# A change to a kernel

A Trainium2 kernel in raw Bass. Each change is traced through the code before it is run; then its result is given, and at the end why.

## The inputs

From the reference program:

~~~python
D_MODEL = 1024
BATCH = 1
SEQ = 512
DEPTH = 1
CHUNK = 64
HEAD_DIM = 64
N_HEADS_SB = 8
N_HEADS_CA = 8
D_SB = N_HEADS_SB * HEAD_DIM
D_CA = N_HEADS_CA * HEAD_DIM
D_MIX = D_SB + D_CA
QUERY_BLOCK = 128
LEFT_CHUNKS = 8
BAND = (LEFT_CHUNKS + 1) * CHUNK
REL_CLIP = 128
N_GROUPS = 4
EXPERTS_PER_GROUP = 8
TOP_K = 2
D_EXPERT = 256
LN_EPS = 1e-5
DEEPNORM_ALPHA = (2.0 * DEPTH) ** 0.25
DEEPNORM_BETA = (8.0 * DEPTH) ** -0.25
kernel_name = "hybrid_stickbreak_chunkrel_hmoe_deepnorm"
_drawn_inputs = setup_inputs
def setup_inputs(seed: int = 0) -> dict:
    key = jax.random.key(seed)
    ks = jax.random.split(key, 16)
    f32 = jnp.float32
    d = D_MODEL
    x = jax.random.normal(ks[0], (BATCH, SEQ, d), f32)
    w_in = jax.random.normal(ks[1], (DEPTH, d, 3 * D_SB + 3 * D_CA), f32) * d ** -0.5
    col_scale = jnp.concatenate([
        jnp.ones((2 * D_SB,), f32), jnp.full((D_SB,), DEEPNORM_BETA, f32),
        jnp.ones((2 * D_CA,), f32), jnp.full((D_CA,), DEEPNORM_BETA, f32)])
    w_in = w_in * col_scale
    w_out = jax.random.normal(ks[2], (DEPTH, D_MIX, d), f32) * D_MIX ** -0.5 * DEEPNORM_BETA
    rel_bias = jax.random.normal(ks[3], (DEPTH, N_HEADS_CA, 2 * REL_CLIP + 1), f32) * 0.1
    ln1_g = 1.0 + 0.01 * jax.random.normal(ks[4], (DEPTH, d), f32)
    ln1_b = 0.01 * jax.random.normal(ks[5], (DEPTH, d), f32)
    w_group = jax.random.normal(ks[6], (DEPTH, d, N_GROUPS), f32) * d ** -0.5
    b_group = 0.01 * jax.random.normal(ks[7], (DEPTH, N_GROUPS), f32)
    w_expert = jax.random.normal(ks[8], (DEPTH, N_GROUPS, d, EXPERTS_PER_GROUP), f32) * d ** -0.5
    b_expert = 0.01 * jax.random.normal(ks[9], (DEPTH, N_GROUPS, EXPERTS_PER_GROUP), f32)
    eshape = (DEPTH, N_GROUPS, EXPERTS_PER_GROUP)
    w_gate = jax.random.normal(ks[10], eshape + (d, D_EXPERT), f32) * d ** -0.5
    w_up = jax.random.normal(ks[11], eshape + (d, D_EXPERT), f32) * d ** -0.5 * DEEPNORM_BETA
    w_down = jax.random.normal(ks[12], eshape + (D_EXPERT, d), f32) * D_EXPERT ** -0.5 * DEEPNORM_BETA
    ln2_g = 1.0 + 0.01 * jax.random.normal(ks[13], (DEPTH, d), f32)
    ln2_b = 0.01 * jax.random.normal(ks[14], (DEPTH, d), f32)
    return {"x": x, "w_in": w_in, "w_out": w_out, "rel_bias": rel_bias,
            "ln1_g": ln1_g, "ln1_b": ln1_b, "w_group": w_group, "b_group": b_group,
            "w_expert": w_expert, "b_expert": b_expert, "w_gate": w_gate, "w_up": w_up,
            "w_down": w_down, "ln2_g": ln2_g, "ln2_b": ln2_b}
def setup_inputs(seed=0):
    import zlib
    import numpy as np
    out = dict(_drawn_inputs(seed))
    spreads = {}
    factors = {'rel_bias': 8.0,
     'ln1_g': 4.53,
     'ln1_b': 4.153,
     'b_group': 8.0,
     'b_expert': 8.0,
     'ln2_g': 5.481,
     'ln2_b': 5.744}
    for name, (base, spread) in spreads.items():
        noise = np.random.default_rng([zlib.crc32(name.encode()), seed]).standard_normal(out[name].shape)
        drawn = base * np.exp(spread * noise) if base else spread * noise
        out[name] = __import__('jax').numpy.asarray(drawn.astype(out[name].dtype))
    for name, factor in factors.items():
        out[name] = (out[name] * factor).astype(out[name].dtype)
    return out
~~~

## The kernel

This version passes the check below. Parts that the changes do not touch are left out, as marked.

~~~python
from contextlib import ExitStack
import concourse.bass as bass
from concourse import mybir
F32 = mybir.dt.float32
F32R = mybir.dt.float32r
BF16 = mybir.dt.bfloat16
I32 = mybir.dt.int32
ALU = mybir.AluOpType
ACT = mybir.ActivationFunctionType
AX = mybir.AxisListType
P = 128
NEG = -1e30
# ... lines 13 to 16 left out
def build(nc, x, w_in, w_out, rel_bias, ln1_g, ln1_b, w_group, b_group, w_expert, b_expert,
          w_gate, w_up, w_down, ln2_g, ln2_b, out):
    DEPTH, D, _ = w_in.shape
    S = x.shape[1]
    T = S // P
    KD = D // P
# ... lines 23 to 26 left out
    HEADS_CA = rel_bias.shape[1]
    REL = rel_bias.shape[2]
    CLIP = REL // 2
    G = w_group.shape[2]
    EG = w_expert.shape[3]
    E = G * EG
    F = w_gate.shape[4]
    FB = F // P
    ALPHA = (2.0 * DEPTH) ** 0.25
    SCALE = DH ** -0.5
    SLOTS = 64
# ... lines 38 to 52 left out
    with ExitStack() as ctx:
        base = (nc.sbuf_base + 63) // 64 * 64
        top = [base]
        def at(name, shape, dt, offset):
            return nc.alloc_sbuf_tensor_at(name, shape, dt, offset=offset)
# ... lines 58 to 61 left out
            return (n + 31) // 32 * 32
        def sb(name, shape, dt=F32):
            t = at(name, shape, dt, top[0])
            top[0] += size(shape, dt)
            return t
        def sem(name):
            return ctx.enter_context(nc.semaphore(name))
        hx = sb("hx", [P, T, D])
        gain_off = top[0]
        gain = sb("gain", [P, D])
# ... lines 72 to 77 stand in the diff
        nmean = sb("nmean", [P, 2 * T])
        row_sq = sb("row_sq", [P, 2 * T])
        std = sb("std", [P, 2 * T])
        rstd = sb("rstd", [P, 2 * T])
# ... lines 82 to 87 stand in the diff
        idx_get = sb("idx_get", [SLOTS, XES], I32)
        idx_put = sb("idx_put", [SLOTS, 2], I32)
        iota_i = sb("iota_i", [P, SLOTS], I32)
        iota_f = sb("iota_f", [P, SLOTS])
        iota_big = sb("iota_big", [P, EG])
        before = sb("before", [P, P], BF16)
        ones = sb("ones", [P, P], BF16)
        ids_i = sb("ids_i", [P, 2, T, 2], I32)
        ids_f = sb("ids_f", [P, 2, T, 2])
        ids_at = sb("ids_at", [P, 2 * T, 2, E])
        logit = sb("logit", [P, T, G + E])
        gmax = sb("gmax", [P, T])
        gdif = sb("gdif", [P, T, G])
        gexp = sb("gexp", [P, T, G])
# ... lines 102 to 106 left out
        gone = sb("gone", [P, T, G])
        picked = sb("picked", [P, T, G, EG])
# ... lines 109 to 120 left out
        ranked = at("ranked", [P, 2, T, E], F32, y_rows_off)
# ... lines 122 to 129 left out
        arena = (top[0] + 63) // 64 * 64
        top[0] = arena
# ... lines 132 to 134 left out
        bias = sb("bias", [P, HEADS_CA, S])
# ... lines 136 to 146 left out
        mask_off = top[0]
        yT_hi = sb("yT_hi", [P, KD, S], F32R)
        yT_lo = sb("yT_lo", [P, KD, S], F32R)
        arena_end = top[0]
        causal_off = top[0]
        causal = sb("causal", [P, S])
        at_rank = at("at_rank", [P, 2 * T, SLOTS], F32, causal_off)
        line = at("line", [HEADS_CA, LINE], F32, mask_off)
        rb = at("rb", [HEADS_CA, REL], F32, mask_off + 4096)
        assert top[0] <= nc.sbuf_usable_end, (top[0], nc.sbuf_usable_end)
        SLOT = (2 * KD * F + FB * D) * 4
        gate_w, up_w, down_w = [], [], []
        for r in range(RING):
            o = arena + r * SLOT
            gate_w.append(at(f"gate_w{r}", [P, KD, F], F32, o))
            up_w.append(at(f"up_w{r}", [P, KD, F], F32, o + KD * F * 4))
            down_w.append(at(f"down_w{r}", [P, FB, D], F32, o + 2 * KD * F * 4))
        last_slot = arena + (RING - 1) * SLOT
        gain2 = at("gain2", [P, D], F32, last_slot)
        shift2 = at("shift2", [P, D], F32, last_slot + D * 4)
        xe_off = arena + RING * SLOT
        xe = at("xe", [SLOTS, XES, D], F32, xe_off)
        top[0] = xe_off + XES * D * 4
        silu_g = sb("silu_g", [P, 2, F])
        hid = sb("hid", [SLOTS, 2, F])
        hidT = sb("hidT", [P, 2, FB, SLOTS])
        assert top[0] <= nc.sbuf_usable_end
        hT = at("hT", [P, KD, S], F32, arena_end - KD * S * 4)
        first_y = at("first_y", [P, T, D], F32, arena)
        second_y = at("second_y", [P, T, D], F32, arena + T * D * 4)
        bank = ctx.enter_context(nc.psum_tensor("bank", [P, 8, 512], F32))
        SC = bank[:, 0:2, :]
        TR = [bank[:, 2, :], bank[:, 3, :]]
        PQ, PK = bank[:, 4, :], bank[:, 5, :]
        PV = bank[:, 6, :]
        YT = bank[:, 7, :]
        XE = bank[:, 6, :].rearrange("p (c s) -> p c s", c=KD)
        GATE = [bank[0:SLOTS, 4 + i, 0:F] for i in range(2)]
        UP = [bank[SLOTS:2 * SLOTS, 4 + i, 0:F] for i in range(2)]
        HT = [bank[:, 2 + i, 0:FB * SLOTS].rearrange("p (b s) -> p b s", b=FB) for i in range(2)]
        DN = [[bank[j * SLOTS:(j + 1) * SLOTS, i, :] for j in range(2)] for i in range(2)]
# ... lines 188 to 201 left out
        s_abs = sem("s_abs"); s_exp = sem("s_exp"); s_ln = sem("s_ln"); s_relu = sem("s_relu")
        s_scan = sem("s_scan"); s_wlog = sem("s_wlog")
        s_p = sem("s_p")
        s_mx = sem("s_mx"); s_nmx = sem("s_nmx"); s_inv = sem("s_inv")
        s_tr = [sem("s_tr0"), sem("s_tr1")]
        s_wT = [sem("s_wT0"), sem("s_wT1")]
        s_pv = [sem("s_pv0"), sem("s_pv1")]
        s_y = sem("s_y"); s_yt = sem("s_yt"); s_yTh = sem("s_yTh"); s_yTl = sem("s_yTl")
        s_mix = sem("s_mix")
# ... lines 211 to 216 stand in the diff
        s_onehot = sem("s_onehot"); s_rank = sem("s_rank"); s_passes = sem("s_passes")
        s_slots = sem("s_slots"); s_empty = sem("s_empty"); s_lower = sem("s_lower"); s_slotted = sem("s_slotted"); s_idx = sem("s_idx")
        s_xe0 = sem("s_xe0")
        s_gate_w = [sem(f"s_gate_w{r}") for r in range(RING)]
        s_up_w = [sem(f"s_up_w{r}") for r in range(RING)]
        s_down_w = [sem(f"s_down_w{r}") for r in range(RING)]
        s_gidx = sem("s_gidx"); s_pidx = sem("s_pidx")
        s_get = [sem(f"s_get{a}") for a in range(XES)]
        s_xeT = sem("s_xeT"); s_xeTs = sem("s_xeTs")
# ... lines 226 to 230 left out
        s_scaled = sem("s_scaled")
# ... lines 232 to 252 left out
        def _(sp):
            for t in range(T):
                sp.dma_start(hx[:, t, :], x_v[:, t, :]).then_inc(s_x[t], 16)
# ... lines 256 to 259 left out
            for n in range(CHUNKS_V):
# ... lines 261 to 266 left out
                if n == 4:
                    sp.wait_ge(s_line, 2)
                    sp.dma_start(line_dram, line[:, :].unsqueeze(1).broadcast_to([HEADS_CA, P, LINE])).then_inc(s_line_out, 16)
                if n == 6:
                    sp.wait_ge(s_line_out, 16)
                    sp.dma_start(bias[:, :, :], bass.AP(line_dram.tensor, P - 1, [[LINE - 1, P], [P * LINE, HEADS_CA], [1, S]])
                                 ).then_inc(s_bias, 16)
            for first_col, first_pair, pairs in ((0, 0, PAIRS_SB), (3 * D_SB, PAIRS_SB, PAIRS - PAIRS_SB)):
                with sp.Fori(0, pairs) as i:
                    for j in range(2):
                        chunk_free(FIRST_QK + 2 * first_pair + j + 2 * i)
                        sp.nop(nofuse=True)
                        src = w_in_v[:, :, ds(first_col + (1 - j) * D_SB + P * i, P)]
                        sp.dma_start(raw[:, j, :].rearrange("p (c m) -> p c m", c=KD), src).then_inc(s_raw[j], 16)
# ... lines 281 to 286 stand in the diff
                        sp.dma_start(w_route[:, :, 0:G], w_group[0].rearrange("(p c) g -> p c g", p=P)
                                     ).then_inc(s_rw, 16)
                        for g in range(G):
                            sp.dma_start(w_route[:, :, G + g * EG:G + (g + 1) * EG],
                                         w_expert[0, g].rearrange("(p c) e -> p c e", p=P)).then_inc(s_rw, 16)
            def expert_matrix(r, e, which):
                one = slice(e, e + 1) if isinstance(e, int) else ds(e, 1)
                if which == 0:
                    sp.dma_start(gate_w[r][:, :, :].rearrange("p c f -> p (c f)"),
# ... lines 296 to 319 left out
            for t in range(T):
                sp.wait_ge(s_h, t + 1)
                sp.dma_start(h_v[:, t, :], hx[:, t, :]).then_inc(s_hst, 16)
# ... lines 323 to 343 left out
            sp.dma_start(gain2[:, :], everywhere(ln2_g[0], D)).then_inc(s_vec2, 16)
            sp.dma_start(shift2[:, :], everywhere(ln2_b[0], D)).then_inc(s_vec2, 16)
            sp.wait_ge(s_passes, 1)
            n_passes = sp.value_load(passes_i[0:1, 0:1], min_val=0, max_val=S // SLOTS)
# ... lines 348 to 359 left out
            for t in range(T):
                if t < T - 1:
                    sp.wait_ge(s_h, T + t + 1)
                else:
                    sp.wait_ge(s_last, 1)
                sp.dma_start(out_v[:, t, :], hx[:, t, :]).then_inc(s_out, 16)
            sp.wait_ge(s_out, 16 * T)
        @block.gpsimd
        def _(pool):
            pool.memset(ident[:, :], 0.0).then_inc(s_ident, 1)
            pool.wait_ge(s_ident, 1)
            pool.affine_select(out=ident[:, :], in_=ident[:, :], compare_op=ALU.not_equal, fill=1.0, base=0,
                               pattern=[[-1, P]], channel_multiplier=1).then_inc(s_ident, 1)
            pool.memset(causal[:, :], 0.0).then_inc(s_mask, 1)
            pool.wait_ge(s_mask, 1)
# ... lines 375 to 380 stand in the diff
            pool.memset(eps[:, :], LN_EPS).then_inc(s_const, 1)
            pool.wait_ge(s_const, 5)
            pool.affine_select(out=before[:, :], in_=ones[:, :], compare_op=ALU.is_gt, fill=0.0, base=0,
                               pattern=[[1, P]], channel_multiplier=-1).then_inc(s_const, 1)
            def low_part(n, slot):
                pool.wait_ge(s_hi, n + 1)
                nc.gpsimd.tensor_tensor(w_lo[:, slot, :], raw[:, slot, :], w_hi[:, slot, :].bitcast(F32),
                                        ALU.subtract).then_inc(s_lo, 1)
            for n in range(FIRST_QK + 4):
# ... lines 390 to 395 left out
                pool.nop(nofuse=True)
                nc.gpsimd.tensor_scalar(R[:, :, 0:W[b]], Z[:, b % 2, :, 0:W[b]], 0.0, None,
                                        ALU.max).then_inc(s_relu, 1)
            with pool.Fori(0, PAIRS_SB) as i:
                relu(i, 0)
                relu(i, 1)
                low_part(FIRST_QK + 4 + 2 * i, 0)
                relu(i, 2)
                relu(i, 3)
# ... lines 405 to 417 stand in the diff
            pool.wait_ge(s_idx, 1)
            pool.wait_ge(s_xe0, 1)
            def get(a, n, e):
                nc.gpsimd.tensor_copy(idx_get[:, a:a + 1], idx_all[:, 0, ds(e, 1)]).then_inc(s_gidx, 1)
                pool.wait_ge(s_gidx, n + 1)
                pool.nop(nofuse=True)
                pool.indirect_dma_start(
                    out=xe[:, a, :], out_offset=None, in_=h_dram,
                    in_offset=bass.IndirectOffsetOnAxis(ap=idx_get[:, a:a + 1], axis=0), bounds_check=S - 1,
                    oob_is_err=False).then_inc(s_get[a], 16)
            def put(q, n, e):
# ... lines 429 to 433 left out
                pool.indirect_dma_start(
                    out=y_dram, out_offset=bass.IndirectOffsetOnAxis(ap=idx_put[:, q:q + 1], axis=0),
                    in_=y_rows[0:SLOTS, q, :], in_offset=None, bounds_check=2 * S - 1,
# ... lines 437 to 461 left out
            n_passes = pool.value_load(passes_i[0:1, 0:1], min_val=0, max_val=S // SLOTS)
# ... lines 463 to 465 left out
                    pool.nop(nofuse=True)
                    with pool.Fori(0, E) as e:
                        n = E * ps + e
                        get(0, n, e)
                        put(0, n, e)
                        pool.wait_ge(s_put[0], 16 * n + (16 - 8 * E))
                        pool.nop(nofuse=True)
            with pool.Else():
                pool.nop(nofuse=True)
# ... lines 475 to 481 stand in the diff
            act.sem_inc(s_wlog, CREDIT_WLOG)
            act.sem_inc(s_scan, CREDIT_SCAN)
            for h in range(2):
                act.sem_inc(s_tr[h], CREDIT_TR)
                act.sem_inc(s_wT[h], CREDIT_WT)
                act.sem_inc(s_pv[h], CREDIT_PV)
            act.sem_inc(s_y, 1)
            act.sem_inc(s_z, CREDIT_Z)
            act.sem_inc(s_yt, 1)
            act.sem_inc(s_yTl, 1)
            def high_part(n, slot, use, used=None):
# ... lines 493 to 496 left out
                nc.scalar.activation(w_hi[:, slot, :], raw[:, slot, :], ACT.Copy).then_inc(s_hi, 1)
            def turned_x(c):
                act.wait_ge(s_xT, c + 1)
                nc.scalar.activation(xT_hi[:, c, :], bank[:, c, :], ACT.Copy).then_inc(s_xTh, 1)
# ... lines 501 to 511 left out
            for b in (4, 0, 2, 6):
                nc.scalar.activation(values[:, b % 4, (b // 4) * D_SB:(b // 4 + 1) * D_SB], bank[:, b, :],
                                     ACT.Copy).then_inc(s_vout_a, 1)
                if b == 4:
                    high_part(FIRST_QK + 1, 1, FIRST_QK // 2, (s_vused, CHUNKS_V))
            def k_high(i):
# ... lines 518 to 520 left out
                for h in range(2):
                    for half in range(2):
                        ins = nc.scalar.activation(k_hi[half * DH:(half + 1) * DH, h, :],
                                                   PK[h * DH:(h + 1) * DH, :], ACT.Copy)
                    ins.then_inc(s_khi, 1)
            def q_high(i):
                act.wait_ge(s_pq, i + 1)
                for h in range(2):
                    own = slice(h * DH, (h + 1) * DH)
                    ins = nc.scalar.activation(q_both[own, h, :], PQ[own, :], ACT.Copy, scale=SCALE)
# ... lines 531 to 535 left out
            def weights_out(i, o, h=0):
# ... lines 537 to 539 left out
                nc.scalar.activation(wT[:, h, 0:W[b]], TR[h][:, 0:W[b]], ACT.Copy).then_inc(s_wT[h], 1)
            def softplus(i, o):
# ... lines 542 to 547 left out
                nc.scalar.activation(l, l, ACT.Exp, scale=-1.0).then_inc(s_exp, 1)
                act.wait_ge(s_exp, u + 1)
                nc.scalar.activation(l, l, ACT.Ln, bias=1.0).then_inc(s_ln, 1)
# ... lines 551 to 555 left out
            def soft_weights(i, o):
                b, u = ORDER[o], unit(i, o)
                act.wait_ge(s_nmx, u - UNITS * PAIRS_SB + 1)
                for h in range(2):
                    z = Z[:, b % 2, h, 0:W[b]]
                    ins = nc.scalar.activation(z, z, ACT.Exp, bias=nnear[:, b % 2, h:h + 1],
# ... lines 562 to 594 left out
                pair(i, STICK, STICK)
            pair(PAIRS_SB, SOFT, STICK)
            with act.Fori(PAIRS_SB + 1, PAIRS - 1) as i:
                pair(i, SOFT, SOFT)
            pair(PAIRS - 1, SOFT, SOFT)
            weights_out(PAIRS - 1, 2)
            soft_weights(PAIRS - 1, 3)
            weights_out(PAIRS - 1, 3)
            for n in range(FIRST_OUT + 2, CHUNKS):
                high_part(n, n % 2, n // 2, (s_oused, n - 1 - FIRST_OUT))
# ... lines 605 to 616 stand in the diff
                nc.scalar.activation(std[:, n:n + 1], row_sq[:, n:n + 1], ACT.Sqrt, bias=eps[:, 0:1], scale=1.0 / D
                                     ).then_inc(s_sqrt, 1)
            def centre_and_root(first):
                for n in range(first, first + T):
                    centre(n)
                    root(n)
            centre_and_root(0)
            for t in range(T):
                act.wait_ge(s_hT, t + 1)
                nc.scalar.activation(hT[:, 0:KD // 2, t * P:(t + 1) * P],
                                     bank[:, 2 * t, :].rearrange("p (c s) -> p c s", c=KD // 2), ACT.Copy
                                     ).then_inc(s_hTe_act, 1)
            act.wait_ge(s_route, 3)
# ... lines 630 to 639 stand in the diff
                    act.wait_ge(s_prod, n - 1)
                nc.scalar.activation(silu_g[SLOTS:2 * SLOTS, q, :], GATE[q], ACT.Silu).then_inc(s_silu, 1)
            def first_half_out(q, n, put_uses):
                act.wait_ge(s_dn, n + 1)
                if not isinstance(n, int) or n >= 2:
                    act.wait_ge(s_put[q], 16 * put_uses)
                nc.scalar.activation(y_rows[0:SLOTS, q, 0:D // 2], DN[q][0], ACT.Copy).then_inc(s_ya, 1)
            def step(n, q, put_uses, more=True):
# ... lines 648 to 654 stand in the diff
            with act.Fori(1, EXPERT_ROUNDS) as rd:
                for r in range(RING):
                    step(rd * RING + r, r % 2, rd * (RING // 2) + r // 2)
            for n in range(RING * EXPERT_ROUNDS, E):
                step(n, n % 2, n // 2, more=n + 1 < E)
            act.wait_ge(s_passes, 1)
            n_passes = act.value_load(passes_i[0:1, 0:1], min_val=0, max_val=S // SLOTS)
            with act.If(n_passes > 1):
                with act.Fori(1, n_passes) as ps:
                    with act.Fori(0, E) as e:
# ... lines 665 to 671 left out
        def _(dve):
# ... lines 673 to 677 left out
            for c in range(KD):
                dve.wait_ge(s_xTh, c + 1)
                nc.vector.tensor_tensor(xT_lo[:, c, :], bank[:, c, :], xT_hi[:, c, :].bitcast(F32),
                                        ALU.subtract).then_inc(s_xTl, 1)
            dve.wait_ge(s_bias, 16)
            nc.vector.memset(bias[0:P // 2, :, S - P // 2:], NEG).then_inc(s_bmask, 1)
# ... lines 684 to 686 left out
            nc.vector.tensor_scalar(iota_big[:, :], iota_f[:, 0:EG], BIG, None, ALU.add).then_inc(s_bmask, 1)
# ... lines 688 to 690 left out
            for b in (5, 1, 3, 7):
                nc.vector.tensor_copy(values[:, b % 4, (b // 4) * D_SB:(b // 4 + 1) * D_SB], bank[:, b, :]
                                      ).then_inc(s_vout_d, 1)
            def q_out(i):
                dve.wait_ge(s_qhi, i + 1)
                for h in range(2):
                    own, other = slice(h * DH, (h + 1) * DH), slice((1 - h) * DH, (2 - h) * DH)
                    ins = nc.vector.scalar_tensor_tensor(out=q_both[other, h, :], in0=PQ[own, :], scalar=SCALE,
                                                         in1=q_both[own, h, :].bitcast(F32), op0=ALU.mult,
# ... lines 700 to 718 left out
            def masked(i, o):
# ... lines 720 to 722 left out
                nc.vector.tensor_tensor(Z[:, b % 2, :, 0:W[b]], SC[:, :, 0:W[b]],
                                        causal[:, S - W[b]:].unsqueeze(1).broadcast_to([P, 2, W[b]]),
                                        ALU.add).then_inc(s_z, 1)
            def later_sum(i, o):
# ... lines 727 to 729 left out
                for h in range(2):
                    l, r = L[:, b % 2, h, 0:W[b]][:, ::-1], R[:, h, 0:W[b]][:, ::-1]
                    ins = nc.vector.tensor_tensor_scan(l, l, r, 0.0, ALU.add, ALU.add)
# ... lines 733 to 736 left out
            def y_out(i, kind):
# ... lines 738 to 742 left out
                else:
                    dve.wait_ge(s_inv, unit(i + 1, 0) - first_u)
                    nc.vector.tensor_tensor(y_pair[:, :, :].rearrange("p t (h d) -> p t h d", h=2),
                                            PV.rearrange("p (t h d) -> p t h d", t=T, h=2),
                                            pinv[:, :, :].unsqueeze(3).broadcast_to([P, T, 2, DH]),
                                            ALU.mult).then_inc(s_y, 1)
            def pair_out(i):
                dve.wait_ge(s_yt, i + 2)
                nc.vector.tensor_scalar(yT_hi[:, ds(i, 1), :].rearrange("p c s -> p (c s)"), YT, 1.0, None,
                                        ALU.mult).then_inc(s_yTh, 1)
# ... lines 753 to 759 left out
            def biased(i, o):
# ... lines 761 to 763 left out
                heads = bias[:, ds(2 * i - 2 * PAIRS_SB, 2), S - W[b]:]
                nc.vector.tensor_tensor(Z[:, b % 2, :, 0:W[b]], SC[:, :, 0:W[b]], heads, ALU.add).then_inc(s_z, 1)
            def maximum(i, o):
                b, u = ORDER[o], unit(i, o)
                dve.wait_ge(s_z, u + 1 + CREDIT_Z)
                nc.vector.tensor_reduce(near[:, b % 2, :], Z[:, b % 2, :, 0:W[b]], AX.X, ALU.max).then_inc(s_mx, 1)
                dve.wait_ge(s_mx, u - first_u + 1)
                nc.vector.tensor_scalar(nnear[:, b % 2, :], near[:, b % 2, :], -1.0, None, ALU.mult
                                        ).then_inc(s_nmx, 1)
            def inverse(i, o):
# ... lines 774 to 777 left out
                nc.vector.reciprocal(pinv[:, b, :], psumd[:, b % 2, :]).then_inc(s_inv, 1)
# ... lines 779 to 823 left out
            with dve.Fori(PAIRS_SB + 1, PAIRS - 1) as i:
                pair(i, SOFT, SOFT)
            pair(PAIRS - 1, SOFT, SOFT)
            weights_out(PAIRS - 1, 2)
            inverse(PAIRS - 1, 3)
            weights_out(PAIRS - 1, 3)
            y_out(PAIRS - 1, SOFT)
            pair_out(PAIRS - 1)
            def mean(n):
# ... lines 833 to 846 stand in the diff
                                               in1=bank[:, 2 * t:2 * t + 2, :].rearrange("p b n -> p (b n)"),
                                               op0=ALU.mult, op1=ALU.add, accum_out=row_sum[:, t:t + 1]
# ... lines 849 to 863 stand in the diff
            def then(ins):
                steps[0] += 1
                ins.then_inc(s_route, 1)
                dve.wait_ge(s_route, steps[0])
            def across(a, n):
                return a.unsqueeze(2).broadcast_to([P, T, n])
            def iota(n):
                return iota_f[:, 0:n].unsqueeze(1).broadcast_to([P, T, n])
            def first_max(values_, best, index, n):
                then(nc.vector.tensor_tensor(same[:, :, 0:n], values_, across(best, n), ALU.is_equal))
                then(nc.vector.scalar_tensor_tensor(
# ... lines 875 to 882 stand in the diff
            glog = logit[:, :, 0:G]
            then(nc.vector.tensor_reduce(gmax[:, :], glog, AX.X, ALU.max))
            then(nc.vector.tensor_tensor(gdif[:, :, :], glog, across(gmax[:, :], G), ALU.subtract))
            first_max(glog, gmax[:, :], gidx[:, :], G)
            then(nc.vector.tensor_tensor(gone[:, :, :], iota(G), across(gidx[:, :], G), ALU.is_equal))
            then(nc.vector.tensor_tensor(picked[:, :, :, :],
                                         logit[:, :, G:].rearrange("p t (g e) -> p t g e", g=G),
                                         gone[:, :, :].unsqueeze(3).broadcast_to([P, T, G, EG]), ALU.mult))
            then(nc.vector.tensor_reduce(elog[:, :, :], picked[:, :, :, :].rearrange("p t g e -> p t e g"),
                                         AX.X, ALU.add))
            then(nc.vector.tensor_reduce(emax[:, 0, :], elog[:, :, :], AX.X, ALU.max))
            first_max(elog[:, :, :], emax[:, 0, :], eidx[:, 0, :], EG)
            then(nc.vector.tensor_tensor(eone[:, :, :], iota(EG), across(eidx[:, 0, :], EG), ALU.is_equal))
            then(nc.vector.scalar_tensor_tensor(out=elog[:, :, :], in0=eone[:, :, :], scalar=NEG, in1=elog[:, :, :],
                                                op0=ALU.mult, op1=ALU.add))
            then(nc.vector.tensor_reduce(emax[:, 1, :], elog[:, :, :], AX.X, ALU.max))
            first_max(elog[:, :, :], emax[:, 1, :], eidx[:, 1, :], EG)
            nc.vector.tensor_tensor(edif[:, :], emax[:, 1, :], emax[:, 0, :], ALU.subtract).then_inc(s_eexp, 1)
            then(nc.vector.scalar_tensor_tensor(
                out=expert[:, :, :], in0=gidx[:, :].unsqueeze(1).broadcast_to([P, 2, T]), scalar=float(EG),
                in1=eidx[:, :, :], op0=ALU.mult, op1=ALU.add))
# ... lines 904 to 906 left out
            nc.vector.tensor_tensor(chosen_b[:, :, :], chosen[:, 0, :, :], chosen[:, 1, :, :], ALU.add
                                    ).then_inc(s_onehot, 1)
            then(nc.vector.tensor_tensor(
                ids_at[:, :, :, :],
                chosen[:, :, :, :].rearrange("p k t e -> p (k t) e").unsqueeze(2).broadcast_to([P, 2 * T, 2, E]),
                ids_f[:, :, :, :].rearrange("p k t c -> p (k t) c").unsqueeze(3).broadcast_to([P, 2 * T, 2, E]),
                ALU.mult))
            dve.wait_ge(s_rank, 1)
            RK = bank[:, 1, 0:T * E].rearrange("p (t e) -> p t e", t=T)
            for k in range(2):
                ins = nc.vector.tensor_tensor(ranked[:, k, :, :], chosen[:, k, :, :], RK, ALU.mult)
            then(ins)
            then(nc.vector.tensor_reduce(rank[:, :, :], ranked[:, :, :, :], AX.X, ALU.add))
            def fill_slots(ps):
                nc.vector.tensor_tensor(
                    at_rank[:, :, :], iota_f[:, :].unsqueeze(1).broadcast_to([P, 2 * T, SLOTS]),
                    rank[:, :, :].rearrange("p k t -> p (k t)").unsqueeze(2).broadcast_to([P, 2 * T, SLOTS]),
                    ALU.is_equal).then_inc(s_slots, 1)
                dve.wait_ge(s_slotted, ps + 1)
                found = bank[0:SLOTS, 7, 0:2 * E].rearrange("p (c e) -> p c e", c=2)
                nc.vector.tensor_scalar(empty[:, :, :], found, 0.0, float(FAR), ALU.is_equal, ALU.mult
                                        ).then_inc(s_empty, 1)
                dve.wait_ge(s_empty, ps + 1)
                nc.vector.scalar_tensor_tensor(out=idx_all[:, :, :], in0=found, scalar=-1.0, in1=empty[:, :, :],
                                               op0=ALU.add, op1=ALU.add).then_inc(s_idx, 1)
            fill_slots(0)
            then(nc.vector.tensor_reduce(count_f[:, :], bank[:, 2, 0:E], AX.X, ALU.max))
            then(nc.vector.tensor_scalar(count_i[:, :], count_f[:, :], float(SLOTS - 1), None, ALU.add))
            nc.vector.tensor_single_scalar(passes_i[:, :], count_i[:, :], SLOTS.bit_length() - 1,
                                           ALU.logical_shift_right).then_inc(s_passes, 1)
            dve.wait_ge(s_gexp, 1)
            then(nc.vector.tensor_reduce(gsum[:, :], gexp[:, :, :], AX.X, ALU.add))
            then(nc.vector.reciprocal(gprob[:, :], gsum[:, :]))
            dve.wait_ge(s_eexp, 2)
            then(nc.vector.tensor_scalar(esum[:, :], eexp[:, :], 1.0, None, ALU.add))
            then(nc.vector.reciprocal(einv[:, :], esum[:, :]))
            then(nc.vector.tensor_tensor(gate[:, 0, :], einv[:, :], gprob[:, :], ALU.mult))
            then(nc.vector.tensor_tensor(gate[:, 1, :], eexp[:, :], gate[:, 0, :], ALU.mult))
# ... lines 945 to 951 stand in the diff
            def product(q, n):
                dve.wait_ge(s_silu, n + 1)
                if not isinstance(n, int) or n >= 2:
                    dve.wait_ge(s_hidT, n - 1)
                nc.vector.tensor_tensor(hid[:, q, :], silu_g[SLOTS:2 * SLOTS, q, :], UP[q], ALU.mult
                                        ).then_inc(s_prod, 1)
            def turned_out(q, n):
                dve.wait_ge(s_hidT, n + 1)
                if not isinstance(n, int) or n >= 2:
                    dve.wait_ge(s_dn, n - 1)
                nc.vector.tensor_copy(hidT[:, q, :, :], HT[q]).then_inc(s_hid, 1)
            def second_half_out(q, n, put_uses):
# ... lines 964 to 966 left out
                nc.vector.tensor_copy(y_rows[0:SLOTS, q, D // 2:], DN[q][1]).then_inc(s_yd, 1)
            def expert_step(n, q, put_uses, left=2):
                if left >= 2:
                    step(q, n + 2)
                if left >= 1:
                    product(1 - q, n + 1)
                second_half_out(q, n, put_uses)
                if left >= 1:
                    turned_out(1 - q, n + 1)
            step(0, 0)
# ... lines 977 to 984 stand in the diff
            for n in range(RING * EXPERT_ROUNDS, E):
                expert_step(n, n % 2, n // 2, left=E - 1 - n)
            n_passes = dve.value_load(passes_i[0:1, 0:1], min_val=0, max_val=S // SLOTS)
            with dve.If(n_passes > 1):
                with dve.Fori(1, n_passes) as ps:
                    dve.wait_ge(s_put[0], 16 * E * ps + (-8 * E))
                    dve.wait_ge(s_put[1], 16 * (E // 2))
                    nc.vector.tensor_scalar(rank[:, :, :], rank[:, :, :], float(-SLOTS), None, ALU.add
                                            ).then_inc(s_lower, 1)
                    dve.wait_ge(s_lower, ps)
                    fill_slots(ps)
                    with dve.Fori(0, E) as e:
                        n = E * ps + e
                        step(0, n)
                        product(0, n)
                        turned_out(0, n)
                        second_half_out(0, n, n + (-E // 2))
            with dve.Else():
# ... lines 1003 to 1008 stand in the diff
                                               in1=hx[:, t, :], op0=ALU.mult, op1=ALU.add).then_inc(s_res1, 1)
            add_first(0)
            for t in range(T):
                n = T + t
                dve.wait_ge(s_res1, t + 1)
                nc.vector.scalar_tensor_tensor(out=hx[:, t, :], in0=second_y[:, t, :], scalar=gate[:, 1, t:t + 1],
                                               in1=hx[:, t, :], op0=ALU.mult, op1=ALU.add,
                                               accum_out=row_sum[:, n:n + 1]).then_inc(s_res, 1)
                mean(n)
# ... lines 1018 to 1026 stand in the diff
            pe.wait_ge(s_ident, 2)
            for c in range(KD):
                for t in range(T):
                    if c == 0:
                        pe.wait_ge(s_x[t], 16)
                    mm = nc.tensor.transpose(bank[:, c, t * P:(t + 1) * P], hx[:, t, c * P:(c + 1) * P], ident[:, :])
                mm.then_inc(s_xT, 1)
            def split_products(dst, a_hi, a_lo, b_hi, b_lo, start, stop):
                nc.tensor.matmul(dst, a_hi, b_hi, start=start, stop=False)
                nc.tensor.matmul(dst, a_lo, b_hi, start=False, stop=False)
                return nc.tensor.matmul(dst, a_hi, b_lo, start=False, stop=stop)
            for c in range(KD):
                pe.wait_ge(s_lo, c + 1)
                for g in range(2):
                    for t in range(T):
# ... lines 1042 to 1045 left out
                        mm = split_products(bank[:, 4 * g + t, :], xT_hi[:, c, a], xT_lo[:, c, a],
# ... lines 1047 to 1112 left out
            def out_products(t, c):
                for j in range(2):
                    a = slice(t * P, (t + 1) * P)
                    n = slice(j * 512, (j + 1) * 512)
                    mm = split_products(bank[:, 2 * t + j, :], yT_hi[:, c, a], yT_lo[:, c, a],
# ... lines 1118 to 1181 left out
                    mm.then_inc(s_oused, 1)
            def turn_h(t):
                pe.wait_ge(s_h, t + 1)
                for c in range(KD):
                    mm = nc.tensor.transpose(bank[:, 2 * t + c // 4, c % 4 * P:(c % 4 + 1) * P], hx[:, t, c::KD],
                                             ident[:, :])
                mm.then_inc(s_hT, 1)
            def route(t):
                pe.wait_ge(s_hTe_act, t + 1)
# ... lines 1191 to 1201 stand in the diff
            pe.wait_ge(s_const, 6)
            for t in range(T):
                for j in range(t + 1):
                    nc.tensor.matmul(bank[:, 1, t * E:(t + 1) * E], before[:, :] if j == t else ones[:, :],
                                     chosen_b[:, j, :], start=(j == 0), stop=(j == t))
            for t in range(T):
                mm = nc.tensor.matmul(bank[:, 2, 0:E], ones[:, :], chosen_b[:, t, :], start=(t == 0),
                                      stop=(t == T - 1))
            mm.then_inc(s_rank, 1)
            def slots(ps):
                pe.wait_ge(s_slots, ps + 1)
                for j in range(2 * T):
                    mm = nc.tensor.matmul(bank[0:SLOTS, 7, 0:2 * E], at_rank[:, j, :],
# ... lines 1215 to 1218 left out
            def turn_x(a, n, use):
                pe.wait_ge(s_get[a], 16 * use + 16)
                if not isinstance(n, int) or n > 0:
                    pe.wait_ge(s_xeTs, n)
                    pe.nop(nofuse=True)
                for c in range(KD):
                    mm = nc.tensor.transpose(XE[:, c, :], xe[:, a, c::KD], ident[0:SLOTS, 0:SLOTS])
                mm.then_inc(s_xeT, 1)
            def gate_up(q, n, r, use):
                pe.wait_ge(s_gate_w[r], 16 * use + 16)
                pe.wait_ge(s_up_w[r], 16 * use + 16)
                pe.wait_ge(s_xeTs, n + 1)
                if not isinstance(n, int) or n >= 2:
                    pe.wait_ge(s_prod, n - 1)
                for c in range(KD):
                    nc.tensor.matmul(GATE[q], xeT[:, q, c, :], gate_w[r][:, c, :], start=(c == 0), stop=(c == KD - 1))
                    mm = nc.tensor.matmul(UP[q], xeT[:, q, c, :], up_w[r][:, c, :], start=(c == 0),
                                          stop=(c == KD - 1))
                mm.then_inc(s_gu, 1)
            def turn_hidden(q, n):
# ... lines 1239 to 1242 left out
                for b in range(FB):
                    mm = nc.tensor.transpose(HT[q][:, b, :], hid[:, q, b * P:(b + 1) * P], ident[0:SLOTS, 0:SLOTS])
# ... lines 1245 to 1276 left out
            n_passes = pe.value_load(passes_i[0:1, 0:1], min_val=0, max_val=S // SLOTS)
# ... lines 1278 to 1288 left out
_INS = ["x", "w_in", "w_out", "rel_bias", "ln1_g", "ln1_b", "w_group", "b_group", "w_expert", "b_expert",
# ... lines 1290 to 1303 left out
~~~

## The check

Each version is built for the chip and then run in the instruction-level simulator with its race detector on. The run must end, and the outputs must be finite and agree with the reference within bounds. A version can fail by a data race, a semaphore race, a deadlock, NaN or inf, wrong values, a read of memory that it has not written, or a refusal by the build. The simulator fills memory that was never written with NaN and refuses most reads of bytes that still belong to an earlier tile.

## Change 1, to the kernel above

~~~diff
--- before.py
+++ after.py
@@ -72,6 +72,10 @@
         shift = sb("shift", [P, D])
         w_route = sb("w_route", [P, KD, G + E])
         b_route = sb("b_route", [P, G + E])
+        w_gained = sb("w_gained", [P, KD, G + E])
+        shift_dot = sb("shift_dot", [P, G + E])
+        gain_T = sb("gain_T", [P, KD])
+        shift_T = sb("shift_T", [P, KD])
         ident = sb("ident", [P, P])
         eps = sb("eps", [P, 1])
         row_sum = sb("row_sum", [P, 2 * T])
@@ -82,6 +86,8 @@
         y_rows_off = top[0]
         y_rows = sb("y_rows", [P, 2, D])
         squares = at("squares", [P, 2, D], F32, y_rows_off)
+        shifted_w = at("shifted_w", [P, KD, G + E], F32, top[0])
+        ones_f = at("ones_f", [P, P], F32, top[0] + 2048)
         xeT = sb("xeT", [P, 2, KD, SLOTS])
         idx_all = sb("idx_all", [SLOTS, 2, E], I32)
         empty = sb("empty", [SLOTS, 2, E])
@@ -211,6 +217,7 @@
         s_vec = sem("s_vec"); s_vec2 = sem("s_vec2")
         s_res = sem("s_res"); s_mean = sem("s_mean"); s_centred = sem("s_centred"); s_sq = sem("s_sq")
         s_sqrt = sem("s_sqrt"); s_rstd = sem("s_rstd"); s_gain = sem("s_gain"); s_h = sem("s_h")
+        s_gained = sem("s_gained"); s_dot = sem("s_dot"); s_broute = sem("s_broute"); s_xg = sem("s_xg"); s_norm2 = sem("s_norm2"); s_alpha = sem("s_alpha")
         s_hst = sem("s_hst"); s_hT = sem("s_hT"); s_hTe_act = sem("s_hTe_act"); s_hTe_dve = sem("s_hTe_dve"); s_logit = sem("s_logit")
         s_rw = sem("s_rw"); s_last = sem("s_last")
         s_route = sem("s_route"); s_gexp = sem("s_gexp"); s_eexp = sem("s_eexp")
@@ -281,6 +288,8 @@
                 if first_pair == 0:
                     sp.dma_start(gain[:, :], everywhere(ln1_g[0], D)).then_inc(s_vec, 16)
                     sp.dma_start(shift[:, :], everywhere(ln1_b[0], D)).then_inc(s_vec, 16)
+                    sp.dma_start(gain_T[:, :], ln1_g[0].rearrange("(p c) -> p c", p=P)).then_inc(s_rw, 16)
+                    sp.dma_start(shift_T[:, :], ln1_b[0].rearrange("(p c) -> p c", p=P)).then_inc(s_rw, 16)
                     sp.dma_start(b_route[:, 0:G], everywhere(b_group[0], G)).then_inc(s_rw, 16)
                     sp.dma_start(b_route[:, G:], everywhere(b_expert[0], E)).then_inc(s_rw, 16)
                     with nc.allow_non_contiguous_dma(reason="router weights, once, short rows"):
@@ -375,6 +384,7 @@
             pool.affine_select(out=causal[:, (T - 1) * P:], in_=causal[:, (T - 1) * P:], compare_op=ALU.is_gt,
                                fill=NEG, base=0, pattern=[[-1, P]], channel_multiplier=1).then_inc(s_mask, 1)
             pool.memset(ones[:, :], 1.0).then_inc(s_const, 1)
+            pool.memset(ones_f[:, :], 1.0).then_inc(s_dot, 1)
             pool.iota(iota_i[:, :], pattern=[[1, SLOTS]], base=0, channel_multiplier=0).then_inc(s_const, 1)
             pool.iota(ids_i[:, :, :, 0], pattern=[[0, 2], [P, T]], base=1, channel_multiplier=1).then_inc(s_const, 1)
             pool.iota(ids_i[:, :, :, 1], pattern=[[S, 2], [P, T]], base=1, channel_multiplier=1).then_inc(s_const, 1)
@@ -405,13 +415,6 @@
                 low_part(FIRST_QK + 5 + 2 * i, 1)
             for n in range(FIRST_QK + 4 + 2 * PAIRS_SB, CHUNKS):
                 low_part(n, n % 2)
-            def shifted(n, vector=shift):
-                t = n % T
-                pool.wait_ge(s_gain, n + 1)
-                nc.gpsimd.tensor_tensor(hx[:, t, :], hx[:, t, :], vector[:, :], ALU.add).then_inc(s_h, 1)
-            pool.wait_ge(s_vec, 32)
-            for n in range(T):
-                shifted(n)
             pool.wait_ge(s_logit, T)
             pool.memset(xe[:, :, :], 0.0).then_inc(s_xe0, 1)
             pool.wait_ge(s_hst, 16 * T)
@@ -475,7 +478,9 @@
             pool.sem_inc(s_all, 1)
             pool.wait_ge(s_vec2, 32)
             for n in range(T, 2 * T - 1):
-                shifted(n, shift2)
+                t = n % T
+                pool.wait_ge(s_gain, t + 1)
+                nc.gpsimd.tensor_tensor(hx[:, t, :], hx[:, t, :], shift2[:, :], ALU.add).then_inc(s_h, 1)
         @block.scalar
         def _(act):
             nc.scalar.preload_act_table_set("natural_log_exp_and_others")
@@ -605,12 +610,9 @@
             def centre(n):
                 t = n % T
                 act.wait_ge(s_mean, n + 1)
-                nc.scalar.activation(hx[:, t, :], hx[:, t, :], ACT.Identity, bias=nmean[:, n:n + 1]
-                                     ).then_inc(s_centred, 1)
-                act.wait_ge(s_centred, n + 1)
                 if n % T >= 2:
                     act.wait_ge(s_sq, n - 1)
-                nc.scalar.activation(squares[:, t % 2, :], hx[:, t, :], ACT.Square,
+                nc.scalar.activation(squares[:, t % 2, :], hx[:, t, :], ACT.Square, bias=nmean[:, n:n + 1],
                                      accum_out=row_sq[:, n:n + 1]).then_inc(s_sq, 1)
             def root(n):
                 act.wait_ge(s_sq, n + 1)
@@ -630,10 +632,6 @@
             nc.scalar.activation(gexp[:, :, :], gdif[:, :, :], ACT.Exp).then_inc(s_gexp, 1)
             act.wait_ge(s_eexp, 1)
             nc.scalar.activation(eexp[:, :], edif[:, :], ACT.Exp).then_inc(s_eexp, 1)
-            act.wait_ge(s_hst, 16 * T)
-            act.wait_ge(s_hT, T)
-            for t in range(T):
-                nc.scalar.activation(hx[:, t, :], hx[:, t, :], ACT.Copy, scale=ALPHA).then_inc(s_scaled, 1)
             def silu(q, n):
                 act.wait_ge(s_gu, n + 1)
                 if not isinstance(n, int) or n >= 2:
@@ -648,7 +646,6 @@
                 if more:
                     silu(1 - q, n + 1)
                 first_half_out(q, n, put_uses)
-            act.wait_ge(s_scaled, T)
             silu(0, 0)
             for n in range(RING):
                 step(n, n % 2, n // 2)
@@ -833,14 +830,24 @@
                 dve.wait_ge(s_res, n + 1)
                 nc.vector.tensor_scalar(nmean[:, n:n + 1], row_sum[:, n:n + 1], -1.0 / D, None, ALU.mult
                                         ).then_inc(s_mean, 1)
-            def scaled(n, vector=gain):
-                t = n % T
+            def reciprocal(n):
                 dve.wait_ge(s_sqrt, n + 1)
                 nc.vector.reciprocal(rstd[:, n:n + 1], std[:, n:n + 1]).then_inc(s_rstd, 1)
                 dve.wait_ge(s_rstd, n + 1)
-                nc.vector.scalar_tensor_tensor(out=hx[:, t, :], in0=hx[:, t, :], scalar=rstd[:, n:n + 1],
-                                               in1=vector[:, :], op0=ALU.mult, op1=ALU.mult).then_inc(s_gain, 1)
-            dve.wait_ge(s_vec, 32)
+            def normalised(t):
+                reciprocal(t)
+                nc.vector.tensor_scalar(hx[:, t, :], hx[:, t, :], nmean[:, t:t + 1], rstd[:, t:t + 1],
+                                        ALU.add, ALU.mult).then_inc(s_h, 1)
+            dve.wait_ge(s_rw, 16 * (5 + G))
+            nc.vector.tensor_tensor(w_gained[:, :, :], w_route[:, :, :],
+                                    gain_T[:, :].unsqueeze(2).broadcast_to([P, KD, G + E]), ALU.mult
+                                    ).then_inc(s_gained, 1)
+            nc.vector.tensor_tensor(shifted_w[:, :, :], w_route[:, :, :],
+                                    shift_T[:, :].unsqueeze(2).broadcast_to([P, KD, G + E]), ALU.mult
+                                    ).then_inc(s_gained, 1)
+            dve.wait_ge(s_gained, 2)
+            nc.vector.tensor_reduce(shift_dot[:, :], shifted_w[:, :, :].rearrange("p c n -> p n c"), AX.X, ALU.add
+                                    ).then_inc(s_gained, 1)
             for t in range(T):
                 dve.wait_ge(s_mix, t + 1)
                 nc.vector.scalar_tensor_tensor(out=hx[:, t, :], in0=hx[:, t, :], scalar=ALPHA,
@@ -849,15 +856,15 @@
                                                ).then_inc(s_res, 1)
                 mean(t)
                 if t >= 2:
-                    scaled(t - 2)
+                    normalised(t - 2)
             def half_hT(t):
                 dve.wait_ge(s_hT, t + 1)
                 nc.vector.tensor_copy(hT[:, KD // 2:, t * P:(t + 1) * P],
                                       bank[:, 2 * t + 1, :].rearrange("p (c s) -> p c s", c=KD // 2)
                                       ).then_inc(s_hTe_dve, 1)
-            scaled(T - 2)
+            normalised(T - 2)
             half_hT(0)
-            scaled(T - 1)
+            normalised(T - 1)
             for t in range(1, T):
                 half_hT(t)
             steps = [0]
@@ -875,8 +882,11 @@
                     out=cand[:, :, 0:n], in0=same[:, :, 0:n], scalar=-BIG,
                     in1=iota_big[:, 0:n].unsqueeze(1).broadcast_to([P, T, n]), op0=ALU.mult, op1=ALU.add))
                 then(nc.vector.tensor_reduce(index, cand[:, :, 0:n], AX.X, ALU.min))
+            dve.wait_ge(s_dot, 2)
+            nc.vector.tensor_tensor(b_route[:, :], b_route[:, :], bank[:, 1, 0:G + E], ALU.add
+                                    ).then_inc(s_broute, 1)
+            dve.wait_ge(s_broute, 1)
             dve.wait_ge(s_logit, T)
-            dve.wait_ge(s_rw, 16 * (3 + G))
             LG = bank[:, 0, 0:T * (G + E)].rearrange("p (t n) -> p t n", t=T)
             then(nc.vector.tensor_tensor(logit[:, :, :], LG, b_route[:, :].unsqueeze(1).broadcast_to([P, T, G + E]),
                                          ALU.add))
@@ -945,7 +955,12 @@
             def step(q, n):
                 dve.wait_ge(s_xeT, n + 1)
                 wait_gu(n)
-                nc.vector.tensor_copy(xeT[:, q, :, :], XE).then_inc(s_xeTs, 1)
+                nc.vector.tensor_tensor(xeT[:, q, :, :], XE, gain_T[:, :].unsqueeze(2).broadcast_to([P, KD, SLOTS]),
+                                        ALU.mult).then_inc(s_xg, 1)
+                dve.wait_ge(s_xg, n + 1)
+                nc.vector.tensor_tensor(xeT[:, q, :, :], xeT[:, q, :, :],
+                                        shift_T[:, :].unsqueeze(2).broadcast_to([P, KD, SLOTS]), ALU.add
+                                        ).then_inc(s_xeTs, 1)
             def wait_gu(n):
                 if not isinstance(n, int) or n >= 2:
                     dve.wait_ge(s_gu, n - 1)
@@ -977,8 +992,19 @@
             step(1, 1)
             product(0, 0)
             turned_out(0, 0)
+            dve.wait_ge(s_vec, 32)
+            dve.wait_ge(s_hst, 16 * T)
+            dve.wait_ge(s_hT, T)
+            def scaled_rows(t):
+                nc.vector.scalar_tensor_tensor(out=hx[:, t, :], in0=hx[:, t, :], scalar=ALPHA, in1=gain[:, :],
+                                               op0=ALU.mult, op1=ALU.mult).then_inc(s_alpha, 1)
+                dve.wait_ge(s_alpha, t + 1)
+                nc.vector.scalar_tensor_tensor(out=hx[:, t, :], in0=shift[:, :], scalar=ALPHA, in1=hx[:, t, :],
+                                               op0=ALU.mult, op1=ALU.add).then_inc(s_scaled, 1)
             for n in range(RING):
                 expert_step(n, n % 2, n // 2)
+                if 1 <= n <= T:
+                    scaled_rows(n - 1)
             with dve.Fori(1, EXPERT_ROUNDS) as rd:
                 for r in range(RING):
                     expert_step(rd * RING + r, r % 2, rd * (RING // 2) + r // 2)
@@ -1003,6 +1029,13 @@
                 dve.nop(nofuse=True)
             dve.wait_ge(s_scaled, T)
             dve.wait_ge(s_vec2, 32)
+            def gained(n):
+                t = n % T
+                reciprocal(n)
+                nc.vector.tensor_scalar(hx[:, t, :], hx[:, t, :], nmean[:, n:n + 1], rstd[:, n:n + 1],
+                                        ALU.add, ALU.mult).then_inc(s_norm2, 1)
+                dve.wait_ge(s_norm2, t + 1)
+                nc.vector.tensor_tensor(hx[:, t, :], hx[:, t, :], gain2[:, :], ALU.mult).then_inc(s_gain, 1)
             def add_first(t):
                 dve.wait_ge(s_first[t], 32)
                 nc.vector.scalar_tensor_tensor(out=hx[:, t, :], in0=first_y[:, t, :], scalar=gate[:, 0, t:t + 1],
@@ -1018,9 +1051,9 @@
                 if t + 1 < T:
                     add_first(t + 1)
                 if t >= 1:
-                    scaled(n - 1, gain2)
-            scaled(2 * T - 1, gain2)
-            dve.wait_ge(s_gain, 2 * T)
+                    gained(n - 1)
+            gained(2 * T - 1)
+            dve.wait_ge(s_gain, T)
             nc.vector.tensor_tensor(hx[:, T - 1, :], hx[:, T - 1, :], shift2[:, :], ALU.add).then_inc(s_last, 1)
         @block.tensor
         def _(pe):
@@ -1191,11 +1224,15 @@
                 pe.wait_ge(s_hTe_dve, t + 1)
                 for c in range(KD):
                     mm = nc.tensor.matmul(bank[:, 0, t * (G + E):(t + 1) * (G + E)], hT[:, c, t * P:(t + 1) * P],
-                                          w_route[:, c, :], start=(c == 0), stop=(c == KD - 1))
+                                          w_gained[:, c, :], start=(c == 0), stop=(c == KD - 1))
                 mm.then_inc(s_logit, 1)
-            pe.wait_ge(s_rw, 16 * (3 + G))
+            pe.wait_ge(s_gained, 3)
+            pe.wait_ge(s_dot, 1)
             for t in range(T):
                 turn_h(t)
+            pe.wait_ge(s_hTe_dve, 1)
+            nc.tensor.matmul(bank[:, 1, 0:G + E], ones_f[:, :], shift_dot[:, :], start=True,
+                             stop=True).then_inc(s_dot, 1)
             for t in range(T):
                 route(t)
             pe.wait_ge(s_onehot, 1)
~~~

### Trace

**Step 1. The hunks.**
- Allocation: new `w_gained`, `shift_dot`, `gain_T`, `shift_T`. `shifted_w` and `ones_f` lie over `xeT`.
- Semaphores: `s_gained`, `s_dot`, `s_broute`, `s_xg`, `s_norm2`, `s_alpha`.
- SP: two more loads on `s_rw`.
- Pool: memset of `ones_f` on `s_dot`. The first `shifted` loop goes, and the second waits `s_gain >= t + 1`.
- ACT: `centre` no longer writes `hx`, Square takes the bias, and the ALPHA copies and the `s_scaled` wait go.
- DVE: `normalised` increments `s_h`. Added are the `w_gained`/`shift_dot` work, the `b_route` add from bank 1, a two-instruction `step`, `scaled_rows` and `gained`.
- PE: `w_gained` is the router operand, and a ones matmul goes into bank 1.

**Step 2. Do the overlays fit?** `xeT` has 2\*8\*64\*4 = 4096 bytes. `shifted_w` takes 8\*36\*4 = 1152 from 0, and `ones_f` takes 512 from 2048, ending at 2560. Neither leaves `xeT` or touches the other. `xeT` is first written by `step(0, 0)`, after DVE's `dve.wait_ge(s_dot, 2)`. That value needs the PE matmul, which read `ones_f` and had waited for `s_gained` 3, the end of the `shifted_w` read. Growth of permanent space is 1152 + 160 + 32 + 32 = 1376 bytes. The total cannot be formed, since `RING`, `XES` and several buffers are left out. Whether a left-out buffer overlays `y_rows_off` past 8192 bytes or sits at `gain_off` is also not printed.

**Step 3. Loads.** The `s_rw` increments are `gain_T`, `shift_T`, two for `b_route`, one for `w_group` and G = 4 experts: 9\*16 = 144. DVE waits 16\*(5+4) = 144, the full sum, so no partial DMA count can pass it. PE drops its own `s_rw` wait, but `s_gained >= 3` comes from DVE after it. The layout "(p c) -> p c" puts element 8p + c at partition p, column c. `w_route`, `hx[:, t, c::KD]` and `xe[:, a, c::KD]` use the same index.

**Step 4. First norm.** For t = 0: `s_mix` 1, DVE writes `hx` with `row_sum`, `s_res` 1, `s_mean` 1. ACT squares `hx + nmean` with `s_sq` 1, then `root` gives `s_sqrt` 1. At t = 2 DVE calls `normalised(0)`: `reciprocal` waits `s_sqrt` 1 and `s_rstd` 1, then writes `(hx + nmean) * rstd`. Could ACT still be reading the row? `root` waits `s_sq >= n + 1`, so the read is over. Row 3 goes the same way through `normalised(T - 1)`. Two `[P,1]` fp32 scalars share a dtype, as the VectorE page requires. ACT's Square for t = 2 waits `s_sq` 1 before reusing half 0.

**Step 5. Who needed the removed Pool loop?** SP and `turn_h` wait `s_h >= t + 1`, which `normalised` now supplies. Its value also implies that DVE read the out-products from banks 2t and 2t+1, so the transposes may overwrite them. Pool now reaches `s_logit >= T` directly. By then PE has passed every `turn_h` and `route`, so the earlier arena readers are finished before the `xe` memset.

**Step 6. Can PE and DVE block each other?** DVE does `w_gained`, the norms, then `half_hT(0)`, needing `s_hT` 1. PE needs `s_gained` 3, `s_dot` 1 from Pool's early memset, and `s_h` 1. All come earlier in their streams. DVE asks for `s_dot` 2 only after all `half_hT`, while PE issues the ones matmul after `s_hTe_dve` 1. There is no cycle.

**Step 7. Bank 1.** `turn_h(0)` fills banks 0 and 1. DVE reads bank 1 in `half_hT(0)`, and PE waits `s_hTe_dve >= 1` before the ones matmul. Later `half_hT` reads use banks 3, 5, 7, and route writes bank 0. DVE reads columns 0:36 after `s_dot` 2. The rank matmuls overwrite bank 1 only after `s_onehot`, beyond DVE's `s_broute` wait. `start=True` clears no open group in bank 1. Pool's first increment must be present before PE adds the second, so no other increments can meet the wait for 2.

**Step 8. Arithmetic.** Logits become n·(g w) + Σ b w + bias. `shift_dot` sums over c and the ones matmul over p, in fp32, giving each partition the same row. `b_route` is updated in place and `s_broute` is waited before its use. The router is algebraically unchanged and only rounding differs.

**Step 9. Expert input.** `step` reads XE times `gain_T` into `xeT`, waits `s_xg >= n + 1`, then adds `shift_T` and raises `s_xeTs`. PE waits `s_xeTs >= n + 1` for use, and `wait_gu` holds back the overwrite of half q. Trip 0 gives `s_xg` 1, trip 17 gives 18, trip 31 gives 32, and later passes continue with 32\*ps + e. Empty slots were zero and now hold the shift: finite, and their put index stays out of bounds. XE is the only PSUM input of its instruction.

**Step 10. Residual.** `scaled_rows` needs ALPHA\*(n g + b). It waits `s_vec` 32, `s_hst` 64 and `s_hT` 4, so neither the store nor the transposes still read `hx`. Its two instructions are parted by `s_alpha`. Is every row reached? `if 1 <= n <= T` inside `range(RING)` reaches row 3 only at n = 4, so `RING` must be at least 5. With `RING` 4, `s_scaled` would stop at 3 and `dve.wait_ge(s_scaled, T)` would hang.

**Step 11. What do printed lines say of `RING`?** Its value is left out. `r % 2` and `rd * (RING // 2)` make it even. One slot is (4096 + 2048)\*4 = 24576 bytes. The printed permanent buffers come to roughly 46 KiB, leaving about 160 KiB of 208. Six slots are 144 KiB, and `xe` (with `XES` left out) and the hidden buffers come on top. Six likely fits. It also agrees with `gain2` in `last_slot`: slot 5 is last used at n = 29, before the tail experts 30 and 31. Six is likely, not proved, and then n = 1..4 gives all four rows.

**Step 12. Second norm.** `s_gain` starts at zero, since the first norm no longer raises it. `gained(4)` waits `s_sqrt` 5 and `s_norm2` 1, then raises `s_gain` to 1. Pool n = 4 waits 1 and makes `s_h` 5, and SP waits T + 0 + 1 = 5. Pool ends at n = 6 with `s_h` 7, and SP's t = 2 waits 7. Row 3: DVE waits `s_gain` 4, adds `shift2`, raises `s_last`. ACT's read of `hx` is ended by `s_sqrt` before `gained` writes.

**Step 13. Removed waits.** ACT's `s_scaled` wait goes with its ALPHA copies, so `silu(0, 0)` needs only `s_gu`. `s_centred` loses its only printed increments and waits. No printed line still expects `s_gain` to reach 2T.

**Step 14. Weighing.** No printed line gives a certain fault. The doubts rest on unprinted `RING` (a hang if 4) and on an unseen overlay at `gain_off`, now that `gain` and `shift` live into the expert phase. The riskiest new access is the ones matmul into bank 1, closed by `pe.wait_ge(s_hTe_dve, 1)` and `dve.wait_ge(s_dot, 2)`. The forecast is a pass.

Verdict before the run: it passes the check (chance of passing: 77 in 100).

### Result

The version passed the check. It also gave the right result on a Trainium2 chip.

## Why change 1 passed

A near version failed with a data race:

~~~text
PsumBankConflict: PSUM bank conflict (core 0): DVE READ(bank) and the earlier PE WRITE(bank) both use PSUM bank 0, partitions 0-31, and nothing orders them: the earlier instruction is PE instruction #1323 and engine DVE is only synchronized with PE instructions through #1313.
Prior Instruction I-4235 :  PE Matmult out=[dt.float32@bank_set+36:[[4096, 128], [1, 36]]] in=[dt.float32@w_gained_54_set+36:[[288, 128], [1, 36]], dt.float32@hT_159_set+640:[[4096, 128], [1, 128]]] start_tensor_calc=False stop_tensor_calc=False tile_size=(128, 128) tile_position=(0, 0) 
[cut]
~~~

From that version to this one:

~~~diff
--- before.py
+++ after.py
@@ -884,5 +884,5 @@
                 then(nc.vector.tensor_reduce(index, cand[:, :, 0:n], AX.X, ALU.min))
             dve.wait_ge(s_dot, 2)
-            nc.vector.tensor_tensor(b_route[:, :], b_route[:, :], bank[:, 0, T * (G + E):(T + 1) * (G + E)], ALU.add
+            nc.vector.tensor_tensor(b_route[:, :], b_route[:, :], bank[:, 1, 0:G + E], ALU.add
                                     ).then_inc(s_broute, 1)
             dve.wait_ge(s_broute, 1)
@@ -1231,6 +1231,6 @@
             for t in range(T):
                 turn_h(t)
-            pe.wait_ge(s_hTe_act, 1)
-            nc.tensor.matmul(bank[:, 0, T * (G + E):(T + 1) * (G + E)], ones_f[:, :], shift_dot[:, :], start=True,
+            pe.wait_ge(s_hTe_dve, 1)
+            nc.tensor.matmul(bank[:, 1, 0:G + E], ones_f[:, :], shift_dot[:, :], start=True,
                              stop=True).then_inc(s_dot, 1)
             for t in range(T):
~~~

The easiest place to break was the new router constant. DVE reads it from PSUM while PE is free to run the `route` matmuls. `pe.wait_ge(s_gained, 3)` and the `s_dot` waits order its producer and consumer, but nothing holds `route` back until DVE has read it. What keeps it right is the bank: the constant is in `bank[:, 1, 0:G + E]`, while `route` writes only bank 0. `pe.wait_ge(s_hTe_dve, 1)` lets DVE finish its bank 1 read in `half_hT(0)` before the ones matmul. The later rank matmuls in bank 1 wait for `s_onehot`, which DVE raises after `dve.wait_ge(s_broute, 1)`.

The near version put the constant in bank 0, columns 144 to 179, and read it after `dve.wait_ge(s_dot, 2)`. Its message names PE #1323, output `bank_set+36` with `w_gained` as an operand: that is `route(1)`, columns 36 to 71. DVE is synchronized with PE only through #1313, likely the ones matmul. The columns are disjoint, yet the access conflicts. The deciding rule is the PSUM page's: two engines must be ordered by bank × 32-partition quadrant, not by address. The message applies it to bank 0, partitions 0-31. The near version on a chip: not run.

The trace in hindsight. The forecast was right. Step 7 decided it, by placing the constant in bank 1, `route` in bank 0 and the rank matmuls behind `s_onehot`.

Step 9 is false in "Empty slots were zero": `xe` is cleared once, and an out-of-bounds gather leaves the row as it was, so such a slot holds zero only until an earlier `get` into the same `xe` buffer has filled it. The put index still drops the row.

Step 11 was a guess on the unprinted `RING` and `XES`. The pass, with step 10's count, settles that `RING` is at least 5; step 11's evenness then makes it at least 6, and eight slots of 24576 bytes (192 KiB) with `hx`, `gain` and `shift` (24 KiB) would exceed 208 KiB, so it is six. It also settles that the space fits, and leaves no overlay fault at `gain_off` that the check sees.

To carry over. When a change adds a small matmul result that another engine reads, check which matmuls PE may issue before that read is done, and require that they write another bank or another 32-partition quadrant, or wait; disjoint columns of one bank and quadrant do not separate the engines.
